# A change to a kernel

A Trainium2 kernel in raw Bass. Each change is traced through the code before it is run; then its result is given, and at the end why.

## The inputs

From the reference program:

~~~python
D_MODEL = 1024
BATCH = 1
SEQ = 512
DEPTH = 2
N_MEM = 256
HEAD_DIM = 64
ROPE_DIM = HEAD_DIM // 4
ROPE_THETA = 500000.0
RMS_EPS = 1e-6
N_TOK_HEADS = 12
N_MEM_HEADS = 4
MIX_WIDTH = (N_TOK_HEADS + N_MEM_HEADS) * HEAD_DIM
MEM_Q = N_MEM_HEADS * HEAD_DIM
D_FF = ((8 * D_MODEL // 3 + 255) // 256) * 256
Q_BLOCK = 128
DSA_KV_RANK = 128
DSA_NOPE = HEAD_DIM - ROPE_DIM
IDX_HEADS = 8
IDX_DIM = 64
DSA_TOPK_MAX = 256
DSA_COLS = [N_TOK_HEADS * HEAD_DIM, DSA_KV_RANK, ROPE_DIM,
            IDX_HEADS * IDX_DIM, IDX_DIM, IDX_HEADS, MEM_Q]
NSA_GROUPS = 2
NSA_HPG = N_TOK_HEADS // NSA_GROUPS
CMP_LEN = 32
CMP_STRIDE = 16
CMP_HIDDEN = 128
SLC_LEN = 64
SLC_TOP_MAX = 16
WIN = 512
NSA_Q_BLOCK = 64
FORCE_SCORE = 1e9
NSA_KV = NSA_GROUPS * HEAD_DIM
NSA_COLS = [N_TOK_HEADS * HEAD_DIM, NSA_KV, NSA_KV, NSA_KV, NSA_KV, NSA_KV, NSA_KV,
            N_TOK_HEADS * 3, MEM_Q]
N_A = (DEPTH + 1) // 2
N_B = DEPTH // 2
N_MIXERS = 2
N_GLA_LAYERS = (DEPTH + 1) // 2
def setup_inputs(seed=0):
    out = dict(first_inputs(seed))
    for name, value in second_inputs(seed + 1).items():
        if name != "x":
            out[name + "_2"] = value
    return out
def setup_inputs(seed=0):
    import zlib
    import numpy as np
    out = dict(_drawn_inputs(seed))
    spreads = {}
    factors = {'mem_norm': 8.0,
     'dsa_ckv_norm': 4.453,
     'nsa_cmp_pos_k': 64.0,
     'gla_b_gate_up_2': 8.0,
     'swa_sinks_2': 8.0,
     'ffn_norm': 3.913,
     'nsa_cmp_pos_v': 5.606,
     'nsa_cmp_k_w1': 4.038,
     'nsa_cmp_k_w2': 3.84}
    for name, (base, spread) in spreads.items():
        noise = np.random.default_rng([zlib.crc32(name.encode()), seed]).standard_normal(out[name].shape)
        drawn = base * np.exp(spread * noise) if base else spread * noise
        out[name] = __import__('jax').numpy.asarray(drawn.astype(out[name].dtype))
    for name, factor in factors.items():
        out[name] = (out[name] * factor).astype(out[name].dtype)
    return out
~~~

## The kernel

This version passes the check below. Parts that the changes do not touch are left out, as marked.

~~~python
import math
from contextlib import ExitStack
import numpy as np
import concourse.bass as bass
from concourse import mybir
F32 = mybir.dt.float32
F32R = mybir.dt.float32r
BF16 = mybir.dt.bfloat16
I32 = mybir.dt.int32
ALU = mybir.AluOpType
ACT = mybir.ActivationFunctionType
AX = mybir.AxisListType
P = 128
SEQ, D, N_MEM, DEPTH = 512, 1024, 256, 2
KT = D // P
TT = SEQ // P
HD, ROPE = 64, 16
TOK_HEADS, MEM_HEADS = 12, 4
RANK, IDX_HEADS, IDX_DIM, TOPK = 128, 8, 64, 128
D_FF, D_FF2 = 2816, 4096
FT = D_FF // P
HALF_FT = D_FF2 // P // 2
N_CMP = (SEQ - 32) // 16 + 1
CMP_PAIRS = 16
GLA_HEADS, GLA_CHUNK = 4, 64
N_CHUNK = SEQ // GLA_CHUNK
GATE_NORM = 16.0
SWA_PAIRS = 8
EPS = 1e-6
NEG = -1e30
SCALE = HD ** -0.5
RING = 4
RAW = 2
AHEAD = RING - 1
GAINS = ["attn0", "attn1", "ffn0", "ffn1", "final", "mem0", "mem1", "mixpre0", "mixpre1", "mixpost0",
# ... lines 36 to 43 stand in the diff
    jobs = [("memsum", 0)]
    for l in range(DEPTH):
        jobs += [(f"mk{l}.{j}", 1) for j in range(2)] + [(f"mv{l}", 2)]
        if l == 0:
            jobs += [("sum.attn0", 0)]
    jobs += [("ckv", 1), ("ckvsum", 0), ("kidx", 1), ("qidx0", 1), ("rope.kidx", 0)]
    for j in range(1, 4):
        jobs += [(f"qidx{j}", 1), (f"rope.qidx{j - 1}", 0)]
    jobs += [("widx", 1), ("rope.qidx3", 0), ("dsa_k", 1), ("dsa_v", 0), ("rope.dsa_k", 0)]
    jobs += [(f"q0.{j}", 1) for j in range(6)] + [(f"rope.q0.{j}", 0) for j in range(6)]
    jobs += [(f"qmem0.{j}", 1) for j in range(2)]
    for l in range(DEPTH):
        if l == 1:
            for s in ("kc", "vc"):
                jobs += [(f"{s}{g}", 1) for g in range(2)]
            jobs += [(f"ks{g}", 1) for g in range(2)] + [(f"kw{g}", 1) for g in range(2)]
            jobs += [("cmp_hk", 0), ("cmp_hv", 0)]
            jobs += [(f"rope.ks{g}", 0) for g in range(2)] + [(f"rope.kw{g}", 0) for g in range(2)]
            jobs += [("cmp_k", 0), ("cmp_v", 0)]
            jobs += [("q1.0", 1)]
            for j in range(1, 6):
                jobs += [(f"q1.{j}", 1), (f"rope.q1.{j - 1}", 0)]
            jobs += [("vsw.a", 0), ("vsw.b", 2), ("rope.q1.5", 0), ("gates", 1)]
            jobs += [(f"qmem1.{j}", 1) for j in range(2)]
        jobs += [(f"cat{l}.{j}", 0) for j in range(KT)]
        jobs += [(f"wo{l}.{j}", 1) for j in range(KT)]
        jobs += [(f"sum.ffn{l}", 0)]
        jobs += [(f"up{l}.{j}", 1) for j in range(2 * FT)]
        jobs += [(f"down{l}.{j}", 3) for j in range(KT)]
        jobs += [("sum.attn1" if l == 0 else "sum.final", 0)]
    jobs += [("sum.mixpre0", 0), ("glr", 1)]
# ... lines 75 to 84 stand in the diff
            jobs += [(f"scat.{j}", 0) for j in range(KT)]
        jobs += [(f"mix{l}.{j}", 1) for j in range(KT)]
        jobs += [(f"sum.mixpost{l}", 0), (f"sum.mlppre{l}", 0)]
        for half in range(2):
            jobs += [(f"mup{l}{half}.{j}", 1) for j in range(HALF_FT)]
            jobs += [(f"mdown{l}{half}.{j}", 2) for j in range(KT)]
        jobs += [(f"sum.mlppost{l}", 0)]
    return [j for job in jobs for j in ([job, (inverse_of(job[0]), 0)] if "sum" in job[0] and "gosum" not in job[0] else [job])]
JOBS = plan()
JOB, CHUNK, SMALL = {}, {}, {}
_chunks = _small = 0
for _n, (_name, _c) in enumerate(JOBS):
    JOB[_name], CHUNK[_name], SMALL[_name] = _n, _chunks, _small
    _chunks += _c
    _small += _c == 0
N_CHUNKS = _chunks
ROOTS = [name for name, _ in JOBS if "sum" in name]
BURSTS = ["mixpre0", "mlppre0", "mixpre1", "mlppre1"]
FIRST = {"mem0": "mk0.0", "mem1": "mk1.0", "attn0": "mk1.0", "ffn0": "up0.0", "attn1": "kc0", "ffn1": "up1.0", "mixpre0": "glr",
         "mlppre0": "mup00.0", "mixpre1": "sq0", "mlppre1": "mup10.0"}
SUMS = ["mem", "attn0", "ffn0", "attn1", "ffn1", "final", "mixpre0", "mixpost0", "mlppre0", "mlppost0",
        "mixpre1", "mixpost1", "mlppre1", "mlppost1"]
# ... lines 107 to 148 left out
def program(nc, A):
    with ExitStack() as ctx:
# ... lines 151 to 155 left out
        h_hi = sb("h_hi", [P, KT, SEQ], F32R)
        h_lo = sb("h_lo", [P, KT, SEQ], F32R)
        tmp = sb("tmp", [P, 2, SEQ])
# ... lines 159 to 186 left out
        def norm_tile(k):
            return (tmp, sq)[k // 2 % 2][:, k % 2, :]
        prob, probT = tmp, sq
# ... lines 190 to 243 left out
        with ExitStack() as s:
# ... lines 245 to 247 left out
            gsilu = sb("gsilu", [P, KT, SEQ], where=s)
# ... lines 249 to 312 left out
        g_absed, g_logged, g_cummed, g_exped, g_ended, g_gated = (sem("g_absed"), sem("g_logged"), sem("g_cummed"),
                                                                  sem("g_exped"), sem("g_ended"), sem("g_gated"))
        g_diffed, gds_ready, state_made = sem("g_diffed"), sem("gds_ready"), sem("state_made")
        go_made, go_rounded, go_split = sem("go_made"), sem("go_rounded"), sem("go_split")
# ... lines 317 to 325 left out
        def wait_product(eng, name, later=0):
            chunks = dict(JOBS)[name]
            if chunks:
                eng.wait_ge(chunks_used, CHUNK[name] + chunks + later)
            else:
                eng.wait_ge(small_done, SMALL[name] + 1)
# ... lines 332 to 379 left out
        def _(pool):
            def rest(t, per=0, i=0):
                pool.wait_ge(hi_ready, t + 1 + per * i)
                nc.gpsimd.tensor_tensor(w_lo[:, t % RING, :], w_raw[:, t % RAW, :],
                                        w_hi[:, t % RING, :].bitcast(F32), ALU.subtract).then_inc(lo_ready, 1)
# ... lines 385 to 395 left out
            def stage(hh, kind, pair, u, i):
# ... lines 397 to 412 left out
            def attention_begin(at):
                for hh in range(2):
                    stage(hh, *at(0))
# ... lines 416 to 420 left out
            def pair_of_heads(per, at):
                for hh in range(2):
# ... lines 423 to 426 left out
                    if at(per):
                        kind, pair, u, i = at(half[-1])
                        pool.wait_ge(scores_ready, UNIT0[kind] + pair * per + u + 1 + per * i)
                        stage(hh, *at(per))
# ... lines 431 to 433 left out
            def add_normed(name):
                b = SUMMED.index(name)
                for k in range(1, KT, 2):
                    pool.wait_ge(m_scaled, KT * b + k + 1)
                    nc.gpsimd.tensor_tensor(x[:, k, :], x[:, k, :], tmp[:, k % 2, :], ALU.add).then_inc(x_added[1], 1)
            def rest_of_norm(name, hi, lo, n=SEQ):
                for k in range(1, KT, 2):
                    pool.wait_ge(h_rounded, KT * NORMS.index(name) + k + 1)
                    nc.gpsimd.tensor_tensor(lo[:, k, :], norm_tile(k)[:, 0:n], hi[:, k, :].bitcast(F32), ALU.subtract).then_inc(h_ready[1], 1)
            def norms(start, names):
                for name in names:
# ... lines 445 to 453 left out
                    else:
                        rest_of_norm(name, h_hi, h_lo)
# ... lines 456 to 468 left out
        def _(pe):
# ... lines 470 to 474 left out
            def three(out, w, xs, first, last, swap=False, norm=None):
                (wh, wl), (xh, xl) = w, xs
                for n, (a, b) in enumerate(((wh, xh), (wh, xl), (wl, xh))):
                    if norm and n < 2:
                        (rounded, normed)[n](*norm)
# ... lines 480 to 485 left out
            def column_tile(name, hs=(h_hi, h_lo), n=SEQ, last=True, norm=None, cat=None):
                t = CHUNK[name]
                bank_free(JOB[name])
                chunk_ready(t)
                for k in range(KT):
                    if cat == "gla":
                        pe.wait_ge(go_split, k + 1)
                    elif cat:
                        wait_evacuated(pe, f"{cat}.{k}")
                    r = three(of(name)[:, 0:n], slot(t, k), (hs[0][:, k, :], hs[1][:, k, :]), k == 0, last and k == KT - 1,
                              norm=norm and (norm, k))
                if last:
                    r.then_inc(chunks_used, 1)
            def token_tiles(name, chunks, tiles, hs=(h_hi, h_lo)):
# ... lines 500 to 510 left out
            def token_tile(name, hs=(h_hi, h_lo), tiles=TT, width=P, bias=None):
# ... lines 512 to 569 left out
            def scores(kind, pair, u, i):
# ... lines 571 to 593 left out
                elif kind.startswith("swa"):
# ... lines 595 to 610 left out
            def values(kind, pair, u, i):
# ... lines 612 to 621 left out
                for n, kt in enumerate(kts):
                    if kind == "dsa":
                        v = dsa_v[:, kt, :]
                    elif kind.startswith("mem"):
                        v = v_mem[:, l, kt, (2 * pair + hh) * HD:(2 * pair + hh + 1) * HD]
                    elif kind.startswith("swa"):
# ... lines 628 to 632 left out
            def attention_begin(at):
                for u in range(4):
                    scores(*at(u))
                for u in range(2):
                    transposes(*at(u))
            def pair_of_heads(per, at):
                for u in range(per):
                    if at(u + 4):
                        scores(*at(u + 4))
# ... lines 642 to 653 left out
            def up(prefix, tiles, norm):
                n0, t0 = JOB[f"{prefix}.0"], CHUNK[f"{prefix}.0"]
                with pe.Fori(0, tiles // 4) as i:
                    for u in range(4):
                        bank_free(n0 + u, 4, i)
                        chunk_ready(t0 + u, 4, i)
                        for k in range(KT):
                            r = three(bank[(n0 + u) % 2][:, :], slot(t0 + u, k), (h_hi[:, k, :], h_lo[:, k, :]), k == 0, k == KT - 1,
                                      norm=None if u else (norm, k))
# ... lines 663 to 682 left out
            for l in range(DEPTH):
                for j in range(2):
                    column_tile(f"mk{l}.{j}", (mem_hi[l], mem_lo[l]), N_MEM, norm=None if j else f"mem{l}")
# ... lines 686 to 688 left out
            column_tile("ckv", norm="attn0")
            wait_evacuated(pe, "ckv")
            sum_of("ckvsum", [sq[:, 0, :]])
            column_tile("kidx")
            column_tile("qidx0")
            rope("kidx")
            for j in range(1, 4):
                column_tile(f"qidx{j}")
# ... lines 697 to 699 left out
            column_tile("dsa_k", last=False)
# ... lines 701 to 709 left out
            for j in range(3):
                column_tile(f"q0.{j}")
            index_scores(2)
            for j in range(3, 6):
                column_tile(f"q0.{j}")
# ... lines 715 to 717 left out
            for j in range(2):
                column_tile(f"qmem0.{j}")
# ... lines 720 to 727 left out
            for l in range(DEPTH):
                if l == 1:
                    for s_ in ("kc", "vc", "ks", "kw"):
                        for g in range(2):
                            column_tile(f"{s_}{g}", norm="attn1" if f"{s_}{g}" == "kc0" else None)
# ... lines 733 to 752 left out
                    column_tile("q1.0")
                    for j in range(1, 6):
                        column_tile(f"q1.{j}")
# ... lines 756 to 760 left out
                    for j in range(2):
                        column_tile(f"qmem1.{j}")
# ... lines 763 to 765 left out
                    for j in range(2):
                        wait_evacuated(pe, f"qmem1.{j}")
                    pe.wait_ge(q_split, 24)
                    pe.wait_ge(k_split, 5)
                    attention_stream(pe, STREAMS[1], attention_begin, pair_of_heads)
                concat(f"cat{l}", f"mem{l}", UNIT0[f"mem{l}"] + 16)
                for j in range(KT):
                    column_tile(f"wo{l}.{j}", cat=None if j else f"cat{l}")
                sum_squares(f"ffn{l}")
                up(f"up{l}", 2 * FT, f"ffn{l}")
                down(f"down{l}", act_hi, act_lo, FT, 3, 4, FT * l)
                sum_squares("attn1" if l == 0 else "final")
            sum_squares("mixpre0")
            column_tile("glr", norm="mixpre0")
            for h in range(4):
                column_tile(f"gk{h}")
            for h in range(4):
                column_tile(f"gq{h}")
            pe.wait_ge(gla_in, 32)
            for h in range(4):
                bank_free(JOB[f"gz{h}"])
                wait_evacuated(pe, "glr")
# ... lines 788 to 795 stand in the diff
                for a in range(TT):
                    r = nc.tensor.transpose(of(name)[:, a * P:(a + 1) * P], gk[:, h, a * P:(a + 1) * P], ident[:, :])
                r.then_inc(small_done, 1)
                name = f"gatt{h}"
                bank_free(JOB[name])
                for a in range(TT):
                    r = nc.tensor.matmul(of(name)[:, a * P:(a + 1) * P], k_inv[:, h, a * P:(a + 1) * P], gq[:, h, a * P:(a + 1) * P],
                                         start=True, stop=True)
                r.then_inc(small_done, 1)
                wait_evacuated(pe, f"gket{h}")
                bank_free(JOB[f"gds{h}"])
                if h:
                    wait_evacuated(pe, f"gds{h - 1}")
                for n in range(N_CHUNK - 1):
                    o = GLA_CHUNK * (n % 2)
                    if n >= 6:
                        pe.wait_ge(state_made, (N_CHUNK - 2) * h + n - 5)
                    nc.tensor.matmul(state_bank(n), k_endT[o:o + GLA_CHUNK, h % 2, n // 2, :],
                                     gv[o:o + GLA_CHUNK, n // 2, h * 2 * P:(h + 1) * 2 * P], start=True, stop=True).then_inc(
                                         gds_ready if n < N_CHUNK - 2 else small_done, 1)
            def gla_outputs(h):
                wait_evacuated(pe, f"gatt{h}")
                wait_evacuated(pe, f"gds{h}")
                for j in range(2):
                    name = f"go{h}.{j}"
                    bank_free(JOB[name])
                    for a in range(TT):
                        c0 = h * 2 * P + j * P
                        r = nc.tensor.matmul(of(name)[:, a * P:(a + 1) * P], gv[:, a, c0:c0 + P], attT[:, h % 2, a, :], start=True, stop=False)
                        for n in (2 * a, 2 * a + 1):
                            if n:
                                r = nc.tensor.matmul(of(name)[:, n * GLA_CHUNK:(n + 1) * GLA_CHUNK], state[:, h % 2, n, j * P:(j + 1) * P],
                                                     gq[:, h, n * GLA_CHUNK:(n + 1) * GLA_CHUNK], start=False, stop=n % 2 == 1)
                    r.then_inc(small_done, 1)
            def gla_sum(h):
# ... lines 831 to 845 stand in the diff
                    sum_squares("mixpre1")
                    for j in range(KT):
                        column_tile(f"sq{j}", norm=None if j else "mixpre1")
                    for g in range(2):
                        column_tile(f"sk{g}")
                    pe.wait_ge(swa_in, 16)
                    token_tile("sv", bias=sv_b[0:1, :])
                    for name in ("sk0", "sk1", "sv"):
                        wait_evacuated(pe, name)
                    pe.wait_ge(q_split, 40)
                    pe.wait_ge(k_split, 7)
                    attention_stream(pe, STREAMS[2], attention_begin, pair_of_heads)
                    concat("scat", "swa1", UNIT0["swa1"] + 32)
                for j in range(KT):
                    column_tile(f"mix{l}.{j}", cat=None if j else "scat" if l else "gla")
                sum_squares(f"mixpost{l}")
                sum_squares(f"mlppre{l}")
                for half in range(2):
                    up(f"mup{l}{half}", HALF_FT, f"mlppre{l}")
                    down(f"mdown{l}{half}", mact_hi, mact_lo, HALF_FT, 2, 2, 2 * FT + HALF_FT * (2 * l + half))
                sum_squares(f"mlppost{l}")
        @block.scalar
        def _(act):
            following = [0]
            def split(t, per=0, i=0):
# ... lines 871 to 873 left out
                nc.scalar.activation(w_hi[:, t % RING, :], w_raw[:, t % RAW, :], ACT.Copy).then_inc(hi_ready, 1)
            def split_ahead(t):
                while following[0] <= min(t + AHEAD, N_CHUNKS - 1):
                    split(following[0])
# ... lines 878 to 883 left out
            def move(name, out, src=None, func=ACT.Copy, **how):
                product(name)
                nc.scalar.activation(out, of(name)[:, 0:SEQ] if src is None else src, func, **how).then_inc(evacuated[JOB[name] % 2], 1)
# ... lines 887 to 900 left out
            def round_norm(name, hi, n=SEQ):
                for k in range(KT):
                    act.wait_ge(h_made, KT * NORMS.index(name) + k + 1)
                    nc.scalar.activation(hi[:, k, :], norm_tile(k)[:, 0:n], ACT.Copy).then_inc(h_rounded, 1)
# ... lines 905 to 912 left out
            def round_queries(kind, j, tile):
                for part, hi, _ in both_heads(kind, j, tile):
                    nc.scalar.activation(hi, part, ACT.Copy).then_inc(q_rounded, 1)
# ... lines 916 to 931 left out
            def move_transposed(kind, pair, u, i):
# ... lines 933 to 937 left out
                nc.scalar.activation(probT[:, g % 2, 0:n], probT_bank[g % 2][:, 0:n], ACT.Copy).then_inc(probT_ready[g % 2], 1)
# ... lines 939 to 950 left out
            def concat(prefix, n):
                for j in range(KT):
                    name = f"{prefix}.{j}"
                    product(name)
                    nc.scalar.activation(h_hi[:, j, :], of(name)[:, :], ACT.Copy).then_inc(cat_rounded, 1)
            def loop(t0, steps, per, body):
                split_ahead(t0 - 1)
                over = t0 + per * steps + AHEAD > N_CHUNKS
                with act.Fori(0, steps - over) as i:
                    body(i, lambda u: split(t0 + u + AHEAD, per, i))
# ... lines 961 to 964 left out
            def up_gated(l):
                n0, t0 = JOB[f"up{l}.0"], CHUNK[f"up{l}.0"]
                def body(i, ahead):
                    for f in range(2):
# ... lines 969 to 974 left out
                        nc.scalar.activation(sq[:, f, :], bank[b % 2][:, :], ACT.Silu).then_inc(evacuated[b % 2], 1)
                        ahead(2 * f + 1)
                        act.wait_ge(act_made, FT * l + f + 1 + 2 * i)
                        nc.scalar.activation(act_hi[:, bass.ds(2 * i + f, 1), :].rearrange("p a n -> p (a n)"), tmp[:, f, :], ACT.Copy).then_inc(act_rounded, 1)
                loop(t0, FT // 2, 4, body)
            def up_relu(l, half):
                t0, n0 = CHUNK[f"mup{l}{half}.0"], JOB[f"mup{l}{half}.0"]
                c0 = 2 * FT + HALF_FT * (2 * l + half)
                def body(i, ahead):
                    for f in range(4):
# ... lines 985 to 989 left out
                        nc.scalar.activation(mact_hi[:, bass.ds(4 * i + f, 1), :].rearrange("p a n -> p (a n)"), tmp[:, f % 2, :], ACT.Copy).then_inc(act_rounded, 1)
# ... lines 991 to 1022 left out
            for l in range(DEPTH):
                for j in range(2):
                    move(f"mk{l}.{j}", k_mem[:, l, j, :], of(f"mk{l}.{j}")[:, 0:N_MEM])
                move(f"mv{l}", v_mem[:, l, :, :], of(f"mv{l}")[:, :].rearrange("p (a n) -> p a n", a=2))
                if l == 0:
                    deviation("sum.attn0")
                    round_norm("attn0", h_hi)
            product("ckv")
            nc.scalar.activation(ckv[:, :], of("ckv")[:, :], ACT.Copy).then_inc(act_step, 1)
# ... lines 1032 to 1034 left out
            move("kidx", kidx[:, :])
            for j in range(4):
                move(f"qidx{j}", qidx[:, j, :])
            move("widx", widx[:, :, :], of("widx")[:, 0:TT * IDX_HEADS].rearrange("p (a n) -> p a n", a=TT),
                 scale=IDX_HEADS ** -0.5 * IDX_DIM ** -0.5)
            move("dsa_k", dsa_k[:, :])
            move("dsa_v", dsa_v[:, :, :], of("dsa_v")[:, 0:TT * HD].rearrange("p (a n) -> p a n", a=TT))
            index_relu(1)
            act.wait_ge(roped, 6)
            nc.scalar.activation(k_dsa[0][:, :], dsa_k[:, :], ACT.Copy).then_inc(k_rounded, 1)
            for j in range(3):
                move(f"q0.{j}", q0[:, j, :], scale=SCALE)
            index_relu(2)
            for j in range(3, 6):
                move(f"q0.{j}", q0[:, j, :], scale=SCALE)
# ... lines 1050 to 1053 left out
            for j in range(2):
                move(f"qmem0.{j}", qmem0[:, j, :], scale=SCALE)
            attention_stream(act, STREAMS[0], attention_begin, pair_of_heads)
            for l in range(DEPTH):
                if l == 1:
# ... lines 1059 to 1065 left out
                    round_norm("attn1", h_hi)
                    for name in ("kc0", "kc1", "vc0", "vc1"):
                        split_ahead(CHUNK[name])
                    for g in range(2):
                        move(f"ks{g}", k_raw[:, g, :])
                    for g in range(2):
                        move(f"kw{g}", k_raw[:, 2 + g, :])
                    move("cmp_hk", cmp_hk[:, :], of("cmp_hk")[:, 0:2 * N_CMP], ACT.Gelu_apprx_tanh)
                    hidden = of("cmp_hv")[:, 0:2 * N_CMP].rearrange("p (g c) -> p g c", g=2)
                    move("cmp_hv", cmp_hv[:, :, :, 0:N_CMP], hidden.unsqueeze(2).to_broadcast([P, 2, TT, N_CMP]), ACT.Gelu_apprx_tanh)
                    move("cmp_k", k_cmp[:, :], of("cmp_k")[:, 0:2 * N_CMP])
                    product("cmp_v")
                    for a in range(TT):
                        rows = slice(32 * a, 32 * a + 32)
                        r = nc.scalar.activation(v_cmp[rows, :, a * HD:(a + 1) * HD],
                                                 of("cmp_v")[rows, 0:2 * HD].rearrange("p (g n) -> p g n", g=2), ACT.Copy)
                    r.then_inc(evacuated[JOB["cmp_v"] % 2], 1)
                    for n in range(4):
                        act.wait_ge(roped, 13 + n)
                        nc.scalar.activation(k_nsa[0][:, n, :], k_raw[:, n, :], ACT.Copy).then_inc(k_rounded, 1)
# ... lines 1086 to 1088 left out
                    for j in range(6):
                        move(f"q1.{j}", q1[:, j, :], scale=SCALE)
                        if j >= 2:
                            round_rotated(j - 2)
                    move("vsw.a", v_nsa[:, 0:2, :], of("vsw.a")[:, :].rearrange("p (a n) -> p a n", a=2))
                    round_rotated(4)
                    move("vsw.b", v_nsa[:, 2:4, :], of("vsw.b")[:, :].rearrange("p (a n) -> p a n", a=2))
                    round_rotated(5)
                    move("gates", gates[:, :, :], of("gates")[:, 0:TT * 3 * TOK_HEADS].rearrange("p (a n) -> p a n", a=TT), ACT.Sigmoid)
                    for j in range(2):
                        move(f"qmem1.{j}", qmem1[:, j, :], scale=SCALE)
# ... lines 1100 to 1106 left out
                round_norm(f"ffn{l}", h_hi)
# ... lines 1108 to 1116 left out
            round_norm("mixpre0", h_hi)
            move("glr", glr[:, :])
            for h in range(4):
                move(f"gk{h}", gk[:, h, :])
            for h in range(4):
                move(f"gq{h}", gq[:, h, :])
            for h in range(4):
                product(f"gz{h}")
                if h:
                    act.wait_ge(g_cummed, 2 * h)
                nc.scalar.activation(g_ab[:, :], of(f"gz{h}")[:, :], ACT.Abs, bias=col(f"gla_b{h}")).then_inc(g_absed, 1)
                act.wait_ge(g_absed, h + 1)
                nc.scalar.activation(g_ab[:, :], g_ab[:, :], ACT.Exp, scale=-1.0).then_inc(act_step, 1)
                act.wait_ge(act_step, 2 + h)
                nc.scalar.activation(g_ab[:, :], g_ab[:, :], ACT.Ln, bias=1.0).then_inc(g_logged, 1)
                name = f"gv{h}.a"
                move(name, gv[:, 0:2, 2 * h * P:(2 * h + 2) * P], of(name)[:, :].rearrange("p (a n) -> p a n", a=2))
                act.wait_ge(g_cummed, 2 * h + 2)
                act.wait_ge(g_gated, 3 * h)
                nc.scalar.activation(g_exp[:, :], g_cum[:, :], ACT.Exp, scale=1.0 / GATE_NORM).then_inc(g_exped, 1)
                nc.scalar.activation(g_inv[:, :], g_cum[:, :], ACT.Exp, scale=-1.0 / GATE_NORM).then_inc(g_exped, 1)
                act.wait_ge(g_diffed, h + 1)
# ... lines 1139 to 1148 stand in the diff
                    for j in range(2):
                        name = f"go{h}.{j}"
                        product(name)
                        if h:
                            wait_product(act, f"gosum{h - 1}")
                        nc.scalar.activation(g_o[j][:, h, :], of(name)[:, :], ACT.Copy).then_inc(act_step, 1)
# ... lines 1155 to 1164 stand in the diff
                    deviation("sum.mixpre1")
                    round_norm("mixpre1", h_hi)
                    for j in range(KT):
                        split_ahead(CHUNK[f"sq{j}"])
                        wait_evacuated(act, f"sq{j}")
                        round_queries("swa0", j, sq_q[:, j, :])
                    for g in range(2):
                        move(f"sk{g}", sk[:, g, :], func=ACT.Identity, bias=col(f"swa_bk{g}"))
                        wait_evacuated(act, f"sk{g}")
                        nc.scalar.activation(k_swa[0][:, g, :], sk[:, g, :], ACT.Copy).then_inc(k_rounded, 1)
                    move("sv", sv[:, :, :], of("sv")[:, :].rearrange("p (a n) -> p a n", a=TT))
                    attention_stream(act, STREAMS[2], attention_begin, pair_of_heads)
                    concat("scat", 2)
                for j in range(KT):
                    split_ahead(CHUNK[f"mix{l}.{j}"])
                    wait_evacuated(act, f"mix{l}.{j}")
                    square(j, f"mixpost{l}", m[:, j, :])
                deviation(f"sum.mixpost{l}")
                for k in range(KT):
                    act.wait_ge(x_added[k % 2], KT * l + k // 2 + 1)
                    square(k, f"mlppre{l}", x[:, k, :])
                deviation(f"sum.mlppre{l}")
                round_norm(f"mlppre{l}", h_hi)
# ... lines 1188 to 1199 left out
        def _(dve):
# ... lines 1201 to 1212 left out
            def roots_on_diagonal(job, n=SEQ):
                a = n // P
                if job[4:] in BURSTS:
                    b = BURSTS.index(job[4:])
                    wait_product(dve, job)
                    nc.vector.tensor_tensor(diag[:, :].rearrange("p (a n) -> p a n", a=a), of(job)[:, :].rearrange("p (a n) -> p a n", a=a),
                                            ident[:, :].unsqueeze(1).to_broadcast([P, a, P]), ALU.mult).then_inc(evacuated[JOB[job] % 2], 1)
# ... lines 1220 to 1224 left out
                nc.vector.scalar_tensor_tensor(diag[:, 0:n].rearrange("p (a n) -> p a n", a=a), ident[:, :].unsqueeze(1).to_broadcast([P, a, P]),
                                               float(D), inv_root[:, 0:a].unsqueeze(2).to_broadcast([P, a, P]), ALU.mult, ALU.mult).then_inc(diag_ready, 1)
# ... lines 1227 to 1232 left out
            def norm(name, src, hi, lo, rstd, n=SEQ):
                b = NORMS.index(name)
                def whole(k):
                    if k >= 4:
                        dve.wait_ge(h_ready[k % 2], KT // 2 * b + k // 2 - 1)
                    nc.vector.scalar_tensor_tensor(norm_tile(k)[:, 0:n], src[:, k, :], col(name, k), rstd, ALU.mult, ALU.mult).then_inc(h_made, 1)
# ... lines 1239 to 1243 left out
                for k in range(0, KT, 2):
# ... lines 1245 to 1247 left out
                    nc.vector.tensor_tensor(lo[:, k, :], norm_tile(k)[:, 0:n], hi[:, k, :].bitcast(F32), ALU.subtract).then_inc(h_ready[0], 1)
# ... lines 1249 to 1251 left out
            def rope(name):
# ... lines 1253 to 1256 left out
                nc.vector.tensor_tensor(t[:, 0, :], raw, rope_c[:, :], ALU.mult).then_inc(dve_step, 1)
# ... lines 1258 to 1260 left out
                nc.vector.tensor_tensor(t[:, 1, :], of(job)[:, :], rope_s[:, :], ALU.mult).then_inc(evacuated[JOB[job] % 2], 1)
# ... lines 1262 to 1264 left out
            def index_mask(qt):
                n = (qt + 1) * P
                if qt:
# ... lines 1268 to 1271 left out
                    for h in range(IDX_HEADS):
# ... lines 1273 to 1276 left out
                        nc.vector.scalar_tensor_tensor(score[:, 0:n], relu_l[:, c % 2, 0:n], widx[:, qt, h:h + 1], score[:, 0:n],
                                                       ALU.mult, ALU.add).then_inc(idx_added, 1)
                    dve.wait_ge(idx_added, qt * IDX_HEADS)
            def index_top(qt):
                n = (qt + 1) * P
                if qt:
# ... lines 1283 to 1285 left out
                    nc.vector.tensor_scalar(dsa_mask[:, qt, 0:n], score[:, 0:n], -2e38, NEG, ALU.is_gt, ALU.mult).then_inc(dsa_masked, 1)
                else:
                    nc.vector.tensor_copy(dsa_mask[:, 0, 0:P], masks[:, P:2 * P]).then_inc(dsa_masked, 1)
            def rest_of_queries(kind, j, tile):
                dve.wait_ge(q_rounded, 2 * (split_queries(kind)[2] + j) + 2)
                for part, hi, lo in both_heads(kind, j, tile):
                    nc.vector.tensor_tensor(lo, part, hi.bitcast(F32), ALU.subtract).then_inc(q_split, 1)
            def rest_of_keys(n, raw, hi, lo):
                dve.wait_ge(k_rounded, n + 1)
                nc.vector.tensor_tensor(lo, raw, hi.bitcast(F32), ALU.subtract).then_inc(k_split, 1)
            def maximum(kind, pair, u, i):
# ... lines 1297 to 1300 left out
                if compressed(kind, u):
# ... lines 1302 to 1307 left out
                    nc.vector.tensor_tensor(c_shift[:, :, :], src, c_max[:, :, :].to_broadcast([P, TT, 32]), ALU.subtract).then_inc(max_ready, 1)
# ... lines 1309 to 1325 left out
            def output(kind, pair, u, i):
# ... lines 1327 to 1336 left out
                gate, gate2 = (bass.ds((6 * group + hh) * 3 + br + 6 * i, n) for n in (1, 2))
                r1 = g if g < UNIT0["nsa0"] else g - (UNIT0["mem1"] - UNIT0["nsa0"])
                if compressed(kind, u):
# ... lines 1340 to 1346 left out
                    nc.vector.tensor_tensor(c_scale[:, :, :], c_scale[:, :, :], gates[:, :, gate], ALU.mult).then_inc(oscale_ready, 1)
                    dve.wait_ge(oscale_ready, 2 * r2 + 2 + 20 * i)
                    nc.vector.tensor_tensor(o_tok[:, :, of_head], out[:, 0:TT * HD].rearrange("p (a n) -> p a n", a=TT),
                                            c_scale[:, :, :].to_broadcast([P, TT, HD]), ALU.mult).then_inc(o_done, 1)
# ... lines 1351 to 1361 left out
                else:
                    factor = oscale[:, s4:s4 + 1]
                    if br == 1:
# ... lines 1365 to 1368 left out
                        nc.vector.tensor_tensor(oscale[:, s4:s4 + 2], rinv[:, s4:s4 + 2], gates[:, qt, gate2], ALU.mult).then_inc(oscale_ready, 1)
                        dve.wait_ge(oscale_ready, 2 * r2 + 2 + 20 * i)
                dve.wait_ge(pv_done, g + 3 + per * i)
                if nsa:
                    dve.wait_ge(o_done, g + 2 + per * i)
                    nc.vector.scalar_tensor_tensor(o_tok[:, qt, of_head], out[:, 0:HD], factor, o_tok[:, qt, of_head], ALU.mult, ALU.add).then_inc(o_done, 1)
                else:
                    nc.vector.tensor_scalar(o_tok[:, qt, of_head], out[:, 0:HD], factor, None, ALU.mult).then_inc(o_done, 1)
# ... lines 1377 to 1388 left out
            def concat(prefix, n):
                for j in range(KT):
                    name = f"{prefix}.{j}"
                    dve.wait_ge(cat_rounded, KT * n + j + 1)
                    nc.vector.tensor_tensor(h_lo[:, j, :], of(name)[:, :], h_hi[:, j, :].bitcast(F32), ALU.subtract).then_inc(evacuated[JOB[name] % 2], 1)
            def up_gated(l):
                n0, t0 = JOB[f"up{l}.0"], CHUNK[f"up{l}.0"]
                with dve.Fori(0, FT // 2) as i:
                    for f in range(2):
# ... lines 1398 to 1401 left out
                        nc.vector.tensor_tensor(tmp[:, f, :], sq[:, f, :], bank[b % 2][:, :], ALU.mult).then_inc(act_made, 1)
# ... lines 1403 to 1406 left out
                        nc.vector.tensor_tensor(act_lo[:, j, :].rearrange("p a n -> p (a n)"), tmp[:, f, :],
                                                act_hi[:, j, :].rearrange("p a n -> p (a n)").bitcast(F32), ALU.subtract).then_inc(act_ready, 1)
            def up_relu(l, half):
                n0, t0 = JOB[f"mup{l}{half}.0"], CHUNK[f"mup{l}{half}.0"]
                c0, r0 = 2 * FT + HALF_FT * (2 * l + half), HALF_FT * (2 * l + half)
                with dve.Fori(0, HALF_FT // 4) as i:
                    for f in range(4):
                        b = n0 + f
                        dve.wait_ge(relu_done, r0 + f + 1 + 4 * i)
                        nc.vector.tensor_tensor(tmp[:, f % 2, :], sq[:, f % 2, :], bank[b % 2][:, :], ALU.mult).then_inc(act_made, 1)
# ... lines 1417 to 1420 left out
                        nc.vector.tensor_tensor(mact_lo[:, j, :].rearrange("p a n -> p (a n)"), tmp[:, f % 2, :],
                                                mact_hi[:, j, :].rearrange("p a n -> p (a n)").bitcast(F32), ALU.subtract).then_inc(act_ready, 1)
# ... lines 1423 to 1442 left out
            nc.vector.tensor_scalar(nsinks[:, :], sinks[:, :], -1.0, None, ALU.mult).then_inc(consts_made, 1)
# ... lines 1444 to 1447 left out
            for l in range(DEPTH):
                norm(f"mem{l}", memx, mem_hi[l], mem_lo[l], rstd, N_MEM)
# ... lines 1450 to 1453 left out
            norm("attn0", x, h_hi, h_lo, inverse("sum.attn0"))
            release("sum.attn0")
            rstd = inverse("ckvsum")
            nc.vector.scalar_tensor_tensor(ckv_n[:, :], ckv[:, :], col("ckv"), rstd, ALU.mult, ALU.mult).then_inc(ckv_normed, 1)
# ... lines 1458 to 1477 left out
            for l in range(DEPTH):
                if l == 1:
                    norm("attn1", x, h_hi, h_lo, inverse("sum.attn1"))
# ... lines 1481 to 1520 left out
                norm(f"ffn{l}", x, h_hi, h_lo, inverse(f"sum.ffn{l}"))
# ... lines 1522 to 1525 left out
            for k in range(KT):
                nc.vector.scalar_tensor_tensor(x[:, k, :], x[:, k, :], col("final", k), rstd, ALU.mult, ALU.mult).then_inc(x_normed, 1)
            dve.wait_ge(x_normed, KT)
            release("sum.final")
            norm("mixpre0", x, h_hi, h_lo, inverse("sum.mixpre0"))
# ... lines 1531 to 1533 left out
            for h in range(4):
# ... lines 1535 to 1539 left out
                nc.vector.tensor_tensor(g_la[:, :], g_la[:, :], g_ab[:, :], ALU.subtract).then_inc(g_cummed, 1)
                dve.wait_ge(g_cummed, 2 * h + 1)
                nc.vector.tensor_tensor_scan(g_cum[:, :], g_reset[:, :], g_la[:, :], 0.0, ALU.mult, ALU.add).then_inc(g_cummed, 1)
# ... lines 1543 to 1545 left out
                nc.vector.tensor_tensor(g_end[:, :].rearrange("p (n c) -> p n c", c=GLA_CHUNK), last, cum, ALU.subtract).then_inc(g_diffed, 1)
# ... lines 1547 to 1549 left out
                nc.vector.scalar_tensor_tensor(gq[:, h, :], gq[:, h, :], float(P) ** -0.5, g_exp[:, :], ALU.mult, ALU.mult).then_inc(g_gated, 1)
                nc.vector.tensor_tensor(k_inv[:, h, :], gk[:, h, :], g_inv[:, :], ALU.mult).then_inc(g_gated, 1)
                dve.wait_ge(g_exped, 3 * h + 3)
                nc.vector.tensor_tensor(gk[:, h, :], gk[:, h, :], g_end[:, :], ALU.mult).then_inc(g_gated, 1)
            dve.wait_ge(g_gated, 12)
            dve.wait_ge(gla_in, 32)
            step(nc.vector.memset(attT[:, :, :, :], 0.0))
            def gla_scores(h):
                name = f"gatt{h}"
                wait_product(dve, name)
                nc.vector.copy_predicated(attT[:, h % 2, :, :], gla_mask[:, :].unsqueeze(1).to_broadcast([P, TT, P]),
                                          of(name)[:, :].rearrange("p (a n) -> p a n", a=TT)).then_inc(evacuated[JOB[name] % 2], 1)
                for n in range(N_CHUNK - 1):
                    if n < N_CHUNK - 2:
                        dve.wait_ge(gds_ready, (N_CHUNK - 2) * h + n + 1)
                    else:
                        wait_product(dve, f"gds{h}")
                    if n:
                        dve.wait_ge(state_made, (N_CHUNK - 2) * h + n)
                        ins = nc.vector.scalar_tensor_tensor(state[:, h % 2, n + 1, :], state[:, h % 2, n, :], decay[:, h, n:n + 1], state_bank(n),
                                                             ALU.mult, ALU.add)
                    else:
                        ins = nc.vector.tensor_copy(state[:, h % 2, 1, :], state_bank(n))
                    if n < N_CHUNK - 2:
                        ins.then_inc(state_made, 1)
                    else:
                        ins.then_inc(evacuated[JOB[f"gds{h}"] % 2], 1)
            def gla_norm(h):
                wait_product(dve, f"goinv{h}")
                rstd = of(f"goinv{h}")
                for j in range(2):
                    step(nc.vector.scalar_tensor_tensor(tmp[:, j, :], g_o[j][:, h, :], col(f"gla_n{j}"), rstd[:, :], ALU.mult, ALU.mult))
# ... lines 1582 to 1592 stand in the diff
                elif stage == "sum":
# ... lines 1594 to 1599 stand in the diff
                    nc.vector.memset(one_row[:, :], 1.0)
                    norm("mixpre1", x, h_hi, h_lo, rstd)
                    release("sum.mixpre1")
                    for j in range(KT):
                        name = f"sq{j}"
                        wait_product(dve, name)
                        nc.vector.tensor_scalar(sq_q[:, j, :], of(name)[:, :], col("swa_b_q", j), SCALE, ALU.add, ALU.mult).then_inc(evacuated[JOB[name] % 2], 1)
                        if j:
                            rest_of_queries("swa0", j - 1, sq_q[:, j - 1, :])
                    rest_of_queries("swa0", KT - 1, sq_q[:, KT - 1, :])
                    for g in range(2):
                        rest_of_keys(5 + g, sk[:, g, :], k_swa[0][:, g, :], k_swa[1][:, g, :])
                    attention_stream(dve, STREAMS[2], attention_begin, pair_of_heads)
                    concat("scat", 2)
                zero_sum(f"mixpost{l}")
                for j in range(KT):
                    name = f"mix{l}.{j}"
                    wait_product(dve, name)
                    if l == 0:
                        ins = nc.vector.tensor_copy(m[:, j, :], of(name)[:, :])
                    else:
                        ins = nc.vector.tensor_scalar(m[:, j, :], of(name)[:, :], col("swa_b_out", j), None, ALU.add)
                    ins.then_inc(evacuated[JOB[name] % 2], 1)
                    add_square(j, f"mixpost{l}")
                def add_normed(name):
                    rstd = inverse(f"sum.{name}")
                    b = SUMMED.index(name)
                    def scaled(k):
                        if b or k >= 2:
                            dve.wait_ge(x_added[k % 2], KT // 2 * b + k // 2)
                        nc.vector.scalar_tensor_tensor(tmp[:, k % 2, :], m[:, k, :], col(name, k), rstd, ALU.mult, ALU.mult).then_inc(m_scaled, 1)
                    scaled(0)
                    for k in range(0, KT, 2):
                        scaled(k + 1)
                        dve.wait_ge(m_scaled, KT * b + k + 1)
                        nc.vector.tensor_tensor(x[:, k, :], x[:, k, :], tmp[:, 0, :], ALU.add).then_inc(x_added[0], 1)
# ... lines 1636 to 1640 left out
                norm(f"mlppre{l}", x, h_hi, h_lo, inverse(f"sum.mlppre{l}"))
# ... lines 1642 to 1663 left out
def weight_stream(v):
# ... lines 1665 to 1668 left out
    q, ckv, k_rope, q_idx, k_idx, w_idx, q_mem = np.split(w, np.cumsum([768, 128, 16, 512, 64, 8]).tolist(), 1)
    gap = np.zeros((D, HD - ROPE), w.dtype)
    out += [by_columns(a) for a in (ckv, twice(k_idx), q_idx, w_idx, twice(np.concatenate([k_rope, gap], 1)), q, q_mem)]
    for l in range(DEPTH):
        if l == 1:
            w = v["nsa_w_in"][0]
            q, kc, vc, ks, vs, kw, vw, gates, q_mem = np.split(w, np.cumsum([768] + [128] * 6 + [36]).tolist(), 1)
# ... lines 1676 to 1679 left out
        gate, upw = np.split(v["ffn_w_in"][l], 2, 1)
        out.append(interleave(by_columns(gate), by_columns(upw)))
        out.append(by_rows_of(v["ffn_w_down"][l], 3))
    w = v["gla_w_in_2"][0]
    q, k, vv, g, glr = np.split(w, np.cumsum([512, 512, 1024, 1024]).tolist(), 1)
    out += [by_columns(a) for a in (glr, k, q, vv, g)]
    for l in range(DEPTH):
        if l == 1:
            w = v["swa_w_in_2"][0]
            q, k, vv = np.split(w, [1024, 1152], 1)
# ... lines 1690 to 1758 left out
~~~

## The check

Each version is built for the chip and then run in the instruction-level simulator with its race detector on. The run must end, and the outputs must be finite and agree with the reference within bounds. A version can fail by a data race, a semaphore race, a deadlock, NaN or inf, wrong values, a read of memory that it has not written, or a refusal by the build. The simulator fills memory that was never written with NaN and refuses most reads of bytes that still belong to an earlier tile. The race detector takes semaphore waits and drains, with what follows from them, as order. Queue order serves between TensorE's matmuls and transposes, except in the row-tile case below; on another engine it does not order a compute instruction's write after an earlier compute instruction's read, whatever the distance. It also counts as data races, when nothing orders them, two engines on one PSUM bank and 32-partition quadrant, reads included; two matmuls from different row tiles of one tiling mode into one bank and quadrant; and two Pool instructions in which different Q7 cores both read or both write the same 16 partitions, the cores being counted from each operand's start partition. A wait on an engine's compute instruction covers its earlier compute instructions. Most reads of SBUF or PSUM bytes last written under another tensor's name are refused, padding included.

## Change 1, to the kernel above

~~~diff
--- before.py
+++ after.py
@@ -36,8 +36,9 @@
          "mixpost1", "mlppre0", "mlppre1", "mlppost0", "mlppost1", "swa_b_out", "swa_b_q"]
 EXTRA = ["ckv", "gla_b0", "gla_b1", "gla_b2", "gla_b3", "gla_n0", "gla_n1", "swa_bk0", "swa_bk1"]
 N_COLS = len(GAINS) * KT + len(EXTRA)
-GLA_STAGES = [("scores", 0), ("scores", 1), ("outputs", 0), ("scores", 2), ("sum", 0), ("outputs", 1), ("norm", 0), ("scores", 3),
-              ("sum", 1), ("outputs", 2), ("norm", 1), ("sum", 2), ("outputs", 3), ("norm", 2), ("sum", 3), ("norm", 3)]
+GLA_STAGES = [("gate", 0), ("gate", 1), ("scores", 0), ("gate", 2), ("scores", 1), ("gate", 3), ("outputs", 0), ("gate", 4), ("scores", 2), ("sum", 0),
+              ("outputs", 1), ("gate", 5), ("norm", 0), ("scores", 3), ("sum", 1), ("outputs", 2), ("gate", 6), ("norm", 1), ("sum", 2),
+              ("outputs", 3), ("gate", 7), ("norm", 2), ("split", 0), ("sum", 3), ("split", 1), ("norm", 3), ("split", 2), ("split", 3)]
 def inverse_of(job):
     return job.replace("sum", "inv")
 def plan():
@@ -75,10 +76,9 @@
     jobs += [(f"gk{h}", 1) for h in range(4)] + [(f"gq{h}", 1) for h in range(4)]
     for h in range(4):
         jobs += [(f"gz{h}", 0), (f"gv{h}.a", 0), (f"gv{h}.b", 2)]
-    jobs += [(f"gg{j}", 1) for j in range(KT)]
     for stage, h in GLA_STAGES:
-        jobs += {"scores": [(f"gket{h}", 0), (f"gatt{h}", 0), (f"gds{h}", 0)],
-                 "outputs": [(f"go{h}.{j}", 0) for j in range(2)], "sum": [(f"gosum{h}", 0)], "norm": [(f"goinv{h}", 0)]}[stage]
+        jobs += {"gate": [(f"gg{h}", 1)], "scores": [(f"gket{h}", 0), (f"gatt{h}", 0), (f"gds{h}", 0)],
+                 "outputs": [(f"go{h}.{j}", 0) for j in range(2)], "sum": [(f"gosum{h}", 0)], "norm": [(f"goinv{h}", 0)], "split": []}[stage]
     for l in range(DEPTH):
         if l == 1:
             jobs += [("sum.mixpre1", 0)] + [(f"sq{j}", 1) for j in range(KT)] + [(f"sk{g}", 1) for g in range(2)] + [("sv", 1)]
@@ -788,8 +788,6 @@
                 nc.tensor.matmul(of(f"gz{h}")[:, :], w_gate[:, h * P:(h + 1) * P], glr[0:16, :], start=True, stop=True).then_inc(small_done, 1)
                 token_tiles(f"gv{h}.a", 0, (0, 1))
                 token_tiles(f"gv{h}.b", 2, (2, 3))
-            for j in range(KT):
-                column_tile(f"gg{j}")
             def gla_scores(h):
                 name = f"gket{h}"
                 bank_free(JOB[name])
@@ -831,15 +829,17 @@
                 for j in range(2):
                     wait_evacuated(pe, f"go{h}.{j}")
                 sum_of(f"gosum{h}", [sq[:, j, :] for j in range(2)], inverse=False)
-            pe.wait_ge(g_gated, 12)
             for stage, h in GLA_STAGES:
-                if stage == "scores":
+                if stage == "gate":
+                    column_tile(f"gg{h}")
+                elif stage == "scores":
+                    pe.wait_ge(g_gated, 12)
                     gla_scores(h)
                 elif stage == "outputs":
                     gla_outputs(h)
                 elif stage == "sum":
                     gla_sum(h)
-                else:
+                elif stage == "norm":
                     inverse_roots(f"gosum{h}")
             for l in range(DEPTH):
                 if l == 1:
@@ -1139,10 +1139,10 @@
                 nc.scalar.activation(g_end[:, :], g_end[:, :], ACT.Exp, scale=1.0 / GATE_NORM).then_inc(g_exped, 1)
                 name = f"gv{h}.b"
                 move(name, gv[:, 2:4, 2 * h * P:(2 * h + 2) * P], of(name)[:, :].rearrange("p (a n) -> p a n", a=2))
-            for j in range(KT):
-                move(f"gg{j}", gsilu[:, j, :], func=ACT.Silu)
             for stage, h in GLA_STAGES:
-                if stage == "scores":
+                if stage == "gate":
+                    move(f"gg{h}", gsilu[:, h, :], func=ACT.Silu)
+                elif stage == "scores":
                     name = f"gket{h}"
                     move(name, k_endT[:, h % 2, :, :], of(name)[:, :].rearrange("p (a n) -> p a n", a=TT))
                 elif stage == "outputs":
@@ -1155,10 +1155,11 @@
                         nc.scalar.activation(sq[:, j, :], of(name)[:, :], ACT.Square).then_inc(evacuated[JOB[name] % 2], 1)
                 elif stage == "sum":
                     deviation(f"gosum{h}", scale=float(KT // 2))
-                else:
+                elif stage == "split":
+                    wait_product(act, f"gg{KT - 1}")
                     for j in range(2):
                         act.wait_ge(go_made, 2 * h + j + 1)
-                        nc.scalar.activation(h_hi[:, 2 * h + j, :], tmp[:, j, :], ACT.Copy).then_inc(go_rounded, 1)
+                        nc.scalar.activation(h_hi[:, 2 * h + j, :], gsilu[:, 2 * h + j, :], ACT.Copy).then_inc(go_rounded, 1)
             for l in range(DEPTH):
                 if l == 1:
                     act.dma_start(sv_b[0:1, :], A["sv_b"]).then_inc(swa_in, 16)
@@ -1582,11 +1583,12 @@
                     if j:
                         release(f"gosum{h}")
                     wait_evacuated(dve, f"gg{2 * h + j}")
-                    nc.vector.tensor_tensor(tmp[:, j, :], tmp[:, j, :], gsilu[:, 2 * h + j, :], ALU.mult).then_inc(go_made, 1)
+                    nc.vector.tensor_tensor(gsilu[:, 2 * h + j, :], tmp[:, j, :], gsilu[:, 2 * h + j, :], ALU.mult).then_inc(go_made, 1)
+            def gla_split(h):
                 for j in range(2):
                     k = 2 * h + j
                     dve.wait_ge(go_rounded, k + 1)
-                    nc.vector.tensor_tensor(h_lo[:, k, :], tmp[:, j, :], h_hi[:, k, :].bitcast(F32), ALU.subtract).then_inc(go_split, 1)
+                    nc.vector.tensor_tensor(h_lo[:, k, :], gsilu[:, k, :], h_hi[:, k, :].bitcast(F32), ALU.subtract).then_inc(go_split, 1)
             for stage, h in GLA_STAGES:
                 if stage == "scores":
                     gla_scores(h)
@@ -1594,6 +1596,8 @@
                     roots_on_diagonal(f"gosum{h}")
                 elif stage == "norm":
                     gla_norm(h)
+                elif stage == "split":
+                    gla_split(h)
             for l in range(DEPTH):
                 if l == 1:
                     rstd = inverse("sum.mixpre1")
~~~

### Trace

1. Hunks, in order.
- `GLA_STAGES`: gains eight `gate` and four `split` stages; the old stages keep their relative order.
- `plan()`: the `gg{j}` jobs move from one block into the stages; this touches `JOB` parity (bank and `evacuated` index), `CHUNK` and `SMALL`.
- PE: the block of `column_tile(f"gg{j}")` goes; a `gate` branch is added; `pe.wait_ge(g_gated, 12)` moves into `scores`; the `else` becomes `norm`.
- ACT: `move(f"gg{h}", gsilu...)` becomes a stage; the `h_hi` rounding moves from `norm` to `split`, reads `gsilu` in place of `tmp`, and first waits for product `gg7`.
- DVE: the gated product goes to `gsilu[:, 2*h+j, :]` rather than `tmp`; the `h_lo` subtraction becomes `gla_split`, called in `split`.

2. Counts. The stages hold gate 0 to 7, scores 0 to 3, outputs 0 to 3, sum 0 to 3, norm 0 to 3 and split 0 to 3. That is the same job set as before, so the total is unchanged and every job from `mix0.0` on keeps its index and parity. `split` adds `[]`. The dict in `plan` formats unused names for h up to 7, which is harmless. `gg` chunks stay in the order gg0..gg7, after `gv3.b` and before `mix0.0`, which matches `out += [by_columns(a) for a in (glr, k, q, vv, g)]`. PE issues small jobs in stage order, so `SMALL` agrees with `small_done`.

3. Do the weights for a late `gg` deadlock the ring? ACT splits chunk t+3 ahead; that slot was last held by chunk t-1, which PE finishes in an earlier job. For a small job, `CHUNK` is the next chunk: for gket0 it is gg2, so at most gg5 is prepared, needing gg1 used, and PE runs gg1 before gket0. The body of `product` is left out, but either way gg0's own look-ahead reaches gg3, and each gate move extends it. No cycle arises on the printed schedule.

4. Bank cycle by hand. The job order is gg0, gg1, gket0, gatt0, gds0, gg2, gket1, gatt1, gds1, gg3, go0.0, go0.1, gg4, gket2, gatt2, gds2, gosum0, go1.0, go1.1, gg5, goinv0, gket3, gatt3, gds3, gosum1, go2.0, go2.1, gg6, goinv1, gosum2, go3.0, go3.1, gg7, goinv2, gosum3, goinv3.
Job n reuses the bank of n-2. The `wait_evacuated` calls inside PE stages all name earlier jobs: `gket{h}`, `gds{h-1}`, `gatt{h}`, `gds{h}` and `go{h}.{j}`.
The tight cases are those behind goinv, which DVE releases in `gla_norm`. gatt3 waits for goinv0, and norm0 needs gg0 and gg1, long moved. go3.0 waits for goinv1, and norm1 needs gg2 and gg3. goinv3 waits for goinv2, and norm2 needs gg4 and gg5. norm3 needs gg6 and gg7, both before it on ACT.
Each engine walks the same list, so no engine waits on a later stage. Since job n waits for n-2, increments of one `evacuated` parity by ACT and DVE stay ordered, and no `wait_evacuated` can be met by the wrong increment.

5. Does interleaving gates break an input? `column_tile(f"gg{h}")` reads `h_hi` and `h_lo` of mixpre0 until gg7 finishes. Under the old norm placement the ACT copy would have overwritten `h_hi[:, 0, :]` while gg6 and gg7 were still to come. Now the first writer is `split` 0, listed after `("gate", 7)`. ACT runs `wait_product(act, f"gg{KT - 1}")`, that is `chunks_used` at gg7's chunk + 1, incremented by gg7's last matmul. `h_lo` is written by DVE only after `go_rounded >= k + 1`, which follows that ACT wait. Both overwrites are ordered after PE's reads.

6. `gsilu` tile 2h+j: ACT writes it in `move`; DVE waits `wait_evacuated(dve, f"gg{2 * h + j}")`, then multiplies in place. The three operands are full SBUF tiles of one shape from partition 0, and an exact elementwise overlap is not a shifted one. ACT reads the tile after `go_made >= 2*h+j+1`: for h=0 values 1 and 2, for h=3 values 7 and 8, against one increment per product. DVE's `gla_split` re-reads its own product after `go_rounded`, which follows `go_made`. So the read after write on one queue rests on a semaphore round trip, not on issue order, which the Trainium skill's Vector engine page warns is insufficient.

7. Is `tmp` still protected? Previously `go_rounded` stood between a norm's multiplies and ACT copies, which read `tmp`, and the next norm's writes. That wait moved to `split`, so norm1's write of `tmp[:, 0, :]` needs another edge after norm0's multiply, since DVE queue order does not order a write after a read.
- Between norm0 and norm1, DVE runs scores3, which waits on its own `state_made`, and sum1.
- Between norm1 and norm2 only sum2 is left. There DVE issues the `diag` instruction with `diag_ready`, behind norm1's multiplies. If PE's `inverse_roots("gosum2")` waits `diag_ready`, its `small_done` reaches DVE as `wait_product(dve, "goinv2")`, the first line of norm2. The body of `inverse_roots` is left out, but PE must read that `diag` to form goinv2.
- Between norm2 and norm3, split0 waits only for norm0 values, but split1 and sum3 follow; sum3 gives the same chain through goinv3.

A wait on the `diag` instruction covers DVE's earlier ones, so the multiplies of the preceding norm are covered.

8. Is `tmp` read by anyone else in this span? The ACT copy now reads `gsilu`, so that cross-engine reader is gone. Within a norm, j=0 and j=1 use different halves, and `step(...)` precedes each multiply as before. Later writers of `tmp`, such as `scaled(k)`, come after split3's `go_rounded >= 8`.

9. Double buffers under the new order. scores2 rewrites half 0 of `k_endT`, `attT` and `state` after outputs0; scores3 rewrites half 1 after outputs1. Both orders hold in the list, and `product("gket2")` or `wait_product(gatt2)` covers PE's earlier reads. `sq` and `g_o`: ACT's outputs h waits product `gosum{h-1}`, and sum h-1 precedes outputs h for h = 1, 2, 3. `diag` alternates sum, norm, sum, norm as before.

10. `g_gated`: the wait moved, but the old gg block also ran before it. The first read of `gk`, `k_inv` and `gq` is in `gla_scores`, right after the wait; repeated waits at 12 pass.

11. Consumer and lifetime. `mix0.0` waits `go_split` for k+1 = 1..8; DVE increments it in order split 0..3, k = 0..7, so tile k is the right one, with `h_hi[k]` covered through `go_rounded`. `gsilu` now lives until split3 and is scoped to `s`. A later tenant written by PE's consumers after `wait_product(mix0.0)` follows `go_split` 8. Whether some left-out DMA reuses those bytes on an earlier signal cannot be read; no printed line does so.

12. Values: the product silu(g)·normed is the same, and hi/lo are taken from the same fp32 tile. Silu next to the root's function on ACT changes only table loads.

13. Weighing. The riskiest access is the rewriting of `h_hi`, closed by `wait_product(act, f"gg{KT - 1}")`; next is `tmp` between norm1 and norm2, closed through `diag_ready` and `wait_product(dve, f"goinv{h}")`. Remaining doubt lies in left-out allocations and helper bodies. The forecast is a pass.

Verdict before the run: it passes the check (chance of passing: 87 in 100).

### Result

The version passed the check.

## Why change 1 passed

A near version failed with a data race:

~~~text
RaceCondition: Single-core race (core 0)
READ(h_lo) without proper synchronization with prior op WRITE(h_lo) which is DVE instruction #1259, but this READ is only synchronized with DVE instructions through #1258.
Prior Instruction I-15936 : DVE TensorTensor wait:S[go_rounded]>=3 out=[dt.float32r@h_lo_set+1024:[[4096, 128], [1, 512]]] in=[dt.float32@tmp_set:[[1024, 128], [1, 512]], dt.float32@h_hi_set+1024:[[4096, 128], [1, 512]]] op=AluOpType.subtract  update:S[go_split]++1
[cut]
~~~

From that version to this one (the hunks that bear on the fault; 2 others are left out):

~~~diff
--- before.py
+++ after.py
@@ -39,5 +39,5 @@
 GLA_STAGES = [("gate", 0), ("gate", 1), ("scores", 0), ("gate", 2), ("scores", 1), ("gate", 3), ("outputs", 0), ("gate", 4), ("scores", 2), ("sum", 0),
               ("outputs", 1), ("gate", 5), ("norm", 0), ("scores", 3), ("sum", 1), ("outputs", 2), ("gate", 6), ("norm", 1), ("sum", 2),
-              ("outputs", 3), ("gate", 7), ("norm", 2), ("sum", 3), ("norm", 3)]
+              ("outputs", 3), ("gate", 7), ("norm", 2), ("split", 0), ("sum", 3), ("split", 1), ("norm", 3), ("split", 2), ("split", 3)]
 def inverse_of(job):
     return job.replace("sum", "inv")
@@ -1156,8 +1156,9 @@
                 elif stage == "sum":
                     deviation(f"gosum{h}", scale=float(KT // 2))
-                else:
+                elif stage == "split":
+                    wait_product(act, f"gg{KT - 1}")
                     for j in range(2):
                         act.wait_ge(go_made, 2 * h + j + 1)
-                        nc.scalar.activation(h_hi[:, 2 * h + j, :], tmp[:, j, :], ACT.Copy).then_inc(go_rounded, 1)
+                        nc.scalar.activation(h_hi[:, 2 * h + j, :], gsilu[:, 2 * h + j, :], ACT.Copy).then_inc(go_rounded, 1)
             for l in range(DEPTH):
                 if l == 1:
@@ -1583,9 +1584,10 @@
                         release(f"gosum{h}")
                     wait_evacuated(dve, f"gg{2 * h + j}")
-                    nc.vector.tensor_tensor(tmp[:, j, :], tmp[:, j, :], gsilu[:, 2 * h + j, :], ALU.mult).then_inc(go_made, 1)
+                    nc.vector.tensor_tensor(gsilu[:, 2 * h + j, :], tmp[:, j, :], gsilu[:, 2 * h + j, :], ALU.mult).then_inc(go_made, 1)
+            def gla_split(h):
                 for j in range(2):
                     k = 2 * h + j
                     dve.wait_ge(go_rounded, k + 1)
-                    nc.vector.tensor_tensor(h_lo[:, k, :], tmp[:, j, :], h_hi[:, k, :].bitcast(F32), ALU.subtract).then_inc(go_split, 1)
+                    nc.vector.tensor_tensor(h_lo[:, k, :], gsilu[:, k, :], h_hi[:, k, :].bitcast(F32), ALU.subtract).then_inc(go_split, 1)
             for stage, h in GLA_STAGES:
                 if stage == "scores":
@@ -1595,4 +1597,6 @@
                 elif stage == "norm":
                     gla_norm(h)
+                elif stage == "split":
+                    gla_split(h)
             for l in range(DEPTH):
                 if l == 1:
~~~

The place where it could most easily have broken is the rewriting of `h_hi` and `h_lo`. With the gates interleaved, `column_tile(f"gg{h}")` still reads the mixpre0 tiles until gg7, which stands after norm 0 and norm 1 in `GLA_STAGES`. The passing version writes those tiles only in `split`, listed after `("gate", 7)`. ACT first executes `wait_product(act, f"gg{KT - 1}")`, and DVE's `dve.wait_ge(go_rounded, k + 1)` carries that order to `h_lo`. The gated product waits meanwhile in `gsilu`, so `tmp` is free for the next norm.

The near version rounded and subtracted inside `norm`. Its message names DVE instruction I-15936, which waits `go_rounded` >= 3, writes `h_lo` at offset 1024 (tile 2, 512 columns each) from `tmp`, and increments `go_split`: the k = 2 subtraction of norm 1. Gate 6 stands just before norm 1 in the list and gate 7 after it. PE issues goinv1, for which DVE waits in norm 1, after gg6, and `mix0.0` waits for `go_split`, so the printed code leaves gg7's matmuls on PE as the unsynchronised read; the printed part of the message does not name the reader.

The deciding rule is the check's: a read on one engine and a write of the same bytes on another engine need a semaphore path between them, from the write to the read or from the read to the write. `column_tile` without `cat` waits for no `go_split`. Ordering alone would not have saved the values, since `h_lo` would hold GLA output.

The trace in hindsight. The forecast was right. Step 5 decided it: it asked whether interleaved gates lose their input and closed it by `wait_product(act, f"gg{KT - 1}")`, which the near version lacks, and by `go_rounded`, which carries that order to DVE.

Its words "while gg6 and gg7 were still to come" are right for tile 0, since norm 0 stands before gate 6; the message reports tile 2, of norm 1, which stands before gate 7. 

Step 7 rested on the left-out body of `inverse_roots`, steps 3 and 4 on those of `product` and `bank_free`, and step 11 on unseen allocations. The pass settles these for the simulator; on the chip they are not run.

To carry over. When matmuls are moved later among stages that overwrite their input tiles, check that the first overwrite on every writing engine waits for the last of those matmuls, and that the buffer holding the postponed result is not reused meanwhile.
